# A change to a kernel

A Trainium2 kernel in Tile. Each change is traced through the code before it is run; then its result is given, and at the end why.

## The inputs

From the reference program:

~~~python
D_MODEL = 1024
BATCH = 1
SEQ = 256
DEPTH = 2
CHUNK = 64
D_MIX = D_MODEL
POOL_WINDOWS = (2, 4, 8, 16)
N_POOL_GROUPS = len(POOL_WINDOWS)
D_POOL = D_MIX // 4
POOL_GC = D_POOL // N_POOL_GROUPS
D_SGU = D_MIX // 2
SGU_HEADS = 4
SGU_HD = D_SGU // SGU_HEADS
SGU_BLOCK = 128
D_CONV = D_MIX - D_POOL - D_SGU
CONV_W = 3
D_IN = D_POOL + 2 * D_SGU + 3 * D_CONV
SPLITS = (D_POOL, D_POOL + D_SGU, D_POOL + 2 * D_SGU, D_POOL + 2 * D_SGU + D_CONV, D_POOL + 2 * D_SGU + 2 * D_CONV)
D_FF = (7 * D_MODEL) // 2
N_EXPERTS = 8
TOP_K = 2
N_DENSE = (DEPTH + 1) // 2
N_MOE = DEPTH // 2
EPS = 1e-6
kernel_name = "hybrid_pool_sgu_shortconv_moe"
_drawn_inputs = setup_inputs
def setup_inputs(seed: int = 0) -> dict:
    key = jax.random.key(seed)
    ks = jax.random.split(key, 24)
    def nrm(k, shape, scale):
        return jax.random.normal(k, shape, jnp.float32) * scale
    return {
        "x": nrm(ks[0], (BATCH, SEQ, D_MODEL), 1.0),
        "norm1_g": 1.0 + nrm(ks[1], (DEPTH, D_MODEL), 0.05),
        "w_in": nrm(ks[2], (DEPTH, D_MODEL, D_IN), D_MODEL ** -0.5),
        "pool_w": nrm(ks[3], (DEPTH, N_POOL_GROUPS, POOL_GC, POOL_GC), POOL_GC ** -0.5),
        "pool_scale": 1.0 + nrm(ks[4], (DEPTH, D_POOL), 0.1),
        "sgu_ln_g": 1.0 + nrm(ks[5], (DEPTH, D_SGU), 0.05),
        "sgu_ln_b": nrm(ks[6], (DEPTH, D_SGU), 0.02),
        "sgu_w": nrm(ks[7], (DEPTH, SGU_HEADS, SGU_BLOCK, SGU_BLOCK), SGU_BLOCK ** -0.5),
        "sgu_b": 1.0 + nrm(ks[8], (DEPTH, SGU_HEADS, SGU_BLOCK), 0.05),
        "conv_w": nrm(ks[9], (DEPTH, CONV_W, D_CONV), CONV_W ** -0.5),
        "group_g": 1.0 + nrm(ks[10], (DEPTH, D_MIX), 0.05),
        "w_out": nrm(ks[11], (DEPTH, D_MIX, D_MODEL), D_MIX ** -0.5),
        "norm2_g": 1.0 + nrm(ks[12], (DEPTH, D_MODEL), 0.05),
        "ffn_w_gate": nrm(ks[13], (N_DENSE, D_MODEL, D_FF), D_MODEL ** -0.5),
        "ffn_w_up": nrm(ks[14], (N_DENSE, D_MODEL, D_FF), D_MODEL ** -0.5),
        "ffn_w_down": nrm(ks[15], (N_DENSE, D_FF, D_MODEL), D_FF ** -0.5),
        "router_w": nrm(ks[16], (N_MOE, D_MODEL, N_EXPERTS), D_MODEL ** -0.5),
        "router_b": nrm(ks[17], (N_MOE, N_EXPERTS), 0.01),
        "moe_w_gate": nrm(ks[18], (N_MOE, N_EXPERTS, D_MODEL, D_FF), D_MODEL ** -0.5),
        "moe_w_up": nrm(ks[19], (N_MOE, N_EXPERTS, D_MODEL, D_FF), D_MODEL ** -0.5),
        "moe_w_down": nrm(ks[20], (N_MOE, N_EXPERTS, D_FF, D_MODEL), D_FF ** -0.5),
        "final_g": 1.0 + nrm(ks[21], (D_MODEL,), 0.05),
    }
def setup_inputs(seed=0):
    import zlib
    import numpy as np
    out = dict(_drawn_inputs(seed))
    spreads = {}
    factors = {'sgu_ln_b': 3.386, 'router_b': 4.577}
    for name, (base, spread) in spreads.items():
        noise = np.random.default_rng([zlib.crc32(name.encode()), seed]).standard_normal(out[name].shape)
        drawn = base * np.exp(spread * noise) if base else spread * noise
        out[name] = __import__('jax').numpy.asarray(drawn.astype(out[name].dtype))
    for name, factor in factors.items():
        out[name] = (out[name] * factor).astype(out[name].dtype)
    return out
~~~

## The kernel

This version passes the check below. Parts that the changes do not touch are left out, as marked.

~~~python
from contextlib import ExitStack
import concourse.bass as bass
import concourse.tile as tile
from concourse import mybir
from concourse._compat import with_exitstack
F32 = mybir.dt.float32
F32R = mybir.dt.float32r
BF16 = mybir.dt.bfloat16
I32 = mybir.dt.int32
AF = mybir.ActivationFunctionType
ALU = mybir.AluOpType
AX = mybir.AxisListType
PSUM = bass.MemoryType.PSUM
P = 128
D = 1024
T = 256
NB = T // P
KD = D // P
FF = 3584
NPAN = FF // 512
NE = 8
EPS = 1e-6
PAD = 16
OFF = 1000.0
NEG = -3.0e38
C_PS, C_CW, C_GA, C_GC, C_SB, C_RW = 0, 4, 16, 20, 24, 32
# ... lines 27 to 39 stand in the diff
    mxs = ExitStack()
    mx = mxs.enter_context(tc.tile_pool(name="mx", bufs=1))
    ps = ctx.enter_context(tc.tile_pool(name="ps", bufs=4, space=PSUM))
    def bank(tag, name):
        return ps.tile([P, 512], F32, tag=tag, name=name)
    order = []
    def add_mixer(l):
        order.extend(w_in[l * 8 + i] for i in range(8))
# ... lines 48 to 62 stand in the diff
        for kind, e, n in steps:
            src = {"G": g, "U": u, "D": d}[kind]
            order.extend(src[(e * NPAN + n) * 2 + i] for i in range(2))
    dense_steps, moe_steps = panel_steps(1), panel_steps(NE)
    add_mixer(0)
    add_ffn(dense_steps, w_gate, w_up, w_down)
    add_mixer(1)
    moe0 = 2 * len(order)
    add_ffn(moe_steps, m_gate, m_up, m_down)
# ... lines 72 to 91 stand in the diff
    def w_conv(j, eng=None):
        while pos[1] < min(j, 2 * NW):
# ... lines 94 to 114 stand in the diff
            w_conv(i + NWC)
        h, lo = conv.pop(i)
        return (h.rearrange("p (k n) -> p k n", k=k), lo.rearrange("p (k n) -> p k n", k=k))
    def group(k, n):
        first = pos[2]
        w_conv(first + NWC)
        return [piece(k, True) for _ in range(n)]
    def release(chain, n=NWC):
        with ExitStack() as st:
            for ins in chain:
                st.enter_context(tc.issue_after(ins.ins))
            w_conv(min(pos[2] + NWC, pos[1] + n))
    def mm3(o, xh, xl, wh, wl, start, stop):
        nc.tensor.matmul(o, xh, wh, start=start, stop=False)
        nc.tensor.matmul(o, xl, wh, start=False, stop=False)
        nc.tensor.matmul(o, xh, wl, start=False, stop=stop)
    xs = cst.tile([P, NB, D], F32, name="xs")
    con = cst.tile([P, N_CON], F32, name="con")
    par = cst.tile([P, C_WS], F32, name="par")
    rcnt = mx.tile([P, 2, T], F32, name="rcnt")
    wsT = mx.tile([P, 2, 4, P], F32, name="wsT")
    nc.sync.dma_start(xs[:, 0, :512], x[:P, :512])
    nc.scalar.dma_start(con[:, :P], consts[:, :P])
    nc.scalar.dma_start(par, params[:, :C_WS])
    w_dma(1, lambda: nc.sync.dma_start(xs[:, 0, 512:], x[:P, 512:]))
    nc.sync.dma_start(xs[:, 1], x[P:])
    w_dma(2)
    w_dma(4)
    nc.sync.dma_start(wsT, params[:, C_WS:].rearrange("p (l h i) -> p l h i", l=2, h=4))
    nc.sync.dma_start(con[:, P:], consts[:, P:K_RC])
    nc.sync.dma_start(rcnt, consts[:, K_RC:].rearrange("p (c t) -> p c t", c=2))
    def load_rows(l, eng):
        lnr = mx.tile([P, D], F32, tag="lnr", name=f"lnr{l}")
        eng.dma_start(lnr, rows[l].partition_broadcast(P))
        gbr = mx.tile([P, 512], F32, tag="gbr", name=f"gbr{l}")
        eng.dma_start(gbr, rows_s[l].partition_broadcast(P))
        return lnr, gbr
# ... lines 152 to 157 stand in the diff
    mhalf = cst.tile([P, 2], F32, name="mhalf")
    nc.vector.memset(mhalf, -0.5)
    nc.scalar.copy(mhalf[:, 1:2], mhalf[:, 0:1])
    ones_b = cst.tile([P, P], BF16, name="ones_b")
    nc.vector.memset(ones_b, 1.0)
    tri_b = cst.tile([P, P], BF16, name="tri_b")
    rwg = cst.tile([P, KD, NE], F32, name="rwg")
    def load_rest():
        nc.vector.tensor_copy(tri_b, con[:, K_TRI:K_TRI + P])
        nc.gpsimd.memset(wsT[64:, :, :, :64], 0.0)
        nc.vector.tensor_tensor(scg, par[:, C_PS:C_PS + 4], par[:, C_GA:C_GA + 4], op=ALU.mult)
        nc.vector.tensor_tensor(rwg, par[:, C_RW:C_RW + 64].rearrange("p (k e) -> p k e", k=KD),
                                par[:, C_N2 + 8:C_N2 + 16].unsqueeze(2).to_broadcast([P, KD, NE]), op=ALU.mult)
# ... lines 171 to 176 left out
    rb_t = cst.tile([P, NE], F32, name="rb_t")
    nc.gpsimd.dma_start(rb_t, rb.partition_broadcast(P))
    scg = cst.tile([P, 4], F32, name="scg")
    apad = mx.tile([P, 2, PAD + T], F32, name="apad")
    nc.gpsimd.memset(apad[:, :, :PAD], 0.0)
    s_t = mx.tile([P, 2, PAD + T], F32, name="s_t")
    nc.gpsimd.memset(s_t[:, :, :PAD], 0.0)
    t_t = mx.tile([P, 2, PAD + T], F32, name="t_t")
    nc.gpsimd.memset(t_t[:, :, :PAD], 0.0)
# ... lines 186 to 192 stand in the diff
        return (r, i) if ins else r
    last_junk = []
    def stats(b, nm, ins=False):
        junk = t2(f"junk{nm}{b}", BF16)
        last_junk[:] = [junk]
        ss = [col(f"ss{nm}{b}{i}") for i in range(2)]
        for i in range(2):
            q = slice(i * 512, (i + 1) * 512)
            nc.scalar.activation(junk, xs[:, b, q], AF.Square, scale=1.0 / 32.0, accum_out=ss[i])
        tot = col(f"tot{nm}{b}")
        nc.vector.scalar_tensor_tensor(tot, ss[0], EPS, ss[1], op0=ALU.add, op1=ALU.add)
        if ins:
            return (tot, *rstd_of(tot, f"rs{nm}{b}", True))
        return tot, rstd_of(tot, f"rs{nm}{b}")
    def transpose4(src, i, nm, tag="mm"):
        pt = bank(tag, f"tr{nm}")
        for c in range(4):
            nc.tensor.transpose(pt[:, c * P:(c + 1) * P], src[:, (i * 4 + c) * P:(i * 4 + c + 1) * P], ident)
        return pt
    def split(hi, lo, pt):
        return (nc.scalar.copy(hi, pt),
                nc.vector.tensor_tensor(lo, pt, hi.bitcast(F32), op=ALU.subtract))
    def big(name, dt=F32R):
        return sb.tile([P, KD, T], dt, tag="big", name=name, bufs=4)
# ... lines 217 to 228 left out
    def token_products(acc, hT, lT, groups, between=None):
        k0 = 0
        for gi, n in enumerate(groups):
            ws = group(2, n) if n > 1 else [piece(2)]
            for b in range(NB):
                tk = slice(b * P, (b + 1) * P)
                for j in range(2 * n):
                    kk = k0 + j
                    wh, wl = ws[j // 2]
# ... lines 238 to 241 left out
    def channel_products(acc, hT, lT):
        for c in range(2):
            wh, wl = piece(8)
# ... lines 245 to 260 left out
    def mixer(l, hT, lT, tots, rss, after):
        def token_panel(nm, tag):
            acc = [bank(tag, f"{nm}{l}{b}") for b in range(NB)]
            token_products(acc, hT, lT, (3, 1) if nm == "v" else (1, 1, 1, 1))
            return acc
        def channel_panel(nm, tag="mm"):
# ... lines 267 to 272 left out
        pv = token_panel("v", "dn")
# ... lines 274 to 289 left out
        pu = token_panel("u", "mm")
        us = []
# ... lines 292 to 346 left out
        for b in range(NB):
            pt = transpose4(ybs[b], 0, f"yb{l}{b}", "dn").rearrange("p (c t) -> p c t", c=4)
# ... lines 349 to 352 left out
        py = bank("dn", f"py{l}").rearrange("p (c t) -> p c t", c=2)
# ... lines 354 to 383 left out
        def project(acc, b, k, w, first, last):
            wh, wl = w
            tk = slice(b * P, (b + 1) * P)
            for n in range(2):
                q = slice(n * 512, (n + 1) * 512)
                mm3(acc[b][n], yT[:, k, tk], yTl[:, k, tk], wh[:, 0, q], wl[:, 0, q], first, last)
        def project_out(acc, b, r):
            for n in range(2):
                q = slice(n * 512, (n + 1) * 512)
                nc.vector.scalar_tensor_tensor(xs[:, b, q], acc[b][n], r[b], xs[:, b, q], op0=ALU.mult, op1=ALU.add)
        def accs(tag, nm):
            return [[bank(tag, f"o{nm}{l}{b}{n}") for n in range(2)] for b in range(NB)]
        ab = accs("dn", "b")
# ... lines 397 to 403 left out
        rc_s = group_rstd(sqc, "c")
        aa = accs("mm", "a")
        w = piece(1)
        for b in range(NB):
            project(aa, b, 0, w, True, False)
# ... lines 409 to 415 stand in the diff
            project(aa, b, 1, ws[0], False, True)
            with tc.high_priority():
                project_out(aa, b, ra_s)
            project(ac, b, 6, ws[1], True, False)
            project(ac, b, 7, ws[2], False, True)
# ... lines 421 to 425 left out
            elif b == 0:
                release(ch, 1)
    def dense_ffn(hT, lT, rss, after):
        gact, hTs, acc = {}, {}, {}
# ... lines 430 to 432 left out
        for kind, e, n in dense_steps:
            last = n == NPAN - 1
            if kind == "G" and n == 0:
                pp = [bank("mm", f"G0{b}") for b in range(NB)]
                token_products(pp, hT, lT, (3, 1))
                gs = []
                for b in range(NB):
                    gt = t2(f"sg0{b}")
# ... lines 441 to 443 left out
            elif kind == "G":
                for i in range(2):
                    pp = channel_products(bank("mm", f"G{n}{i}"), hT, lT)
                    gt = t2(f"sg{n}{i}")
# ... lines 448 to 450 left out
            elif kind == "U":
                for i in range(2):
                    pp = channel_products(bank("mm", f"U{n}{i}"), hT, lT)
                    if n == 0:
                        pt = bank("mm", f"gT{i}")
# ... lines 456 to 459 left out
                        gt = t2(f"sgT{i}")
                        nc.vector.tensor_tensor(v(gt), v(pt), rB, op=ALU.mult)
                    else:
                        gt = gact.pop((n, i))
                        nc.gpsimd.tensor_tensor(v(gt), v(gt), rB, op=ALU.mult)
                    nc.vector.tensor_tensor(gt, gt, pp, op=ALU.mult)
                    hh, hl = t2(f"hh{n}{i}", F32R), t2(f"hl{n}{i}", F32R)
                    split(hh, hl, gt)
                    hTs[n, i] = (v(hh), v(hl))
            else:
                if n == 0:
                    for b in range(NB):
                        for i in range(2):
                            acc[b, i] = bank("dn", f"dn{b}{i}")
                k0 = 0
                for g in (1, 3) if last else (1, 1, 1, 1):
                    ws = group(1, g) if g > 1 else [piece(1)]
                    for b in range(NB):
                        tk = slice(b * P, (b + 1) * P)
                        for j, (wh, wl) in enumerate(ws):
                            hh, hl = hTs[n, (k0 + j) // 2]
                            c = (k0 + j) % 2
                            for i in range(2):
                                q = slice(i * 512, (i + 1) * 512)
                                mm3(acc[b, i], hh[:, c, tk], hl[:, c, tk], wh[:, 0, q], wl[:, 0, q],
                                    n == 0 and k0 + j == 0, last and k0 + j == 3)
                        if last and k0 > 0:
                            with tc.high_priority():
                                for i in range(2):
                                    q = slice(i * 512, (i + 1) * 512)
# ... lines 490 to 497 stand in the diff
    selb = cst.tile([P, NB, NE], BF16, name="selb")
    rsx = cst.tile([P, NB, 2], F32R, name="rsx")
    last_pow = []
    def route_block(b, xh, xl):
        pts = [transpose4(xs[:, b], i, f"r{b}{i}") for i in range(2)]
        xT = []
        for i in range(2):
            t = t2(f"rT{b}{i}")
            if i == 0:
                nc.scalar.copy(t, pts[i])
            else:
                nc.vector.tensor_copy(t, pts[i])
            xT.append(t.rearrange("p (c t) -> p c t", c=4))
        _, rs, pw = stats(b, "r", True)
        plt = bank("mm", f"plt{b}")
        for k in range(KD):
            nc.tensor.matmul(plt[:NE, :P], rwg[:, k], xT[k // 4][:, k % 4], start=k == 0, stop=k == KD - 1)
        lt = sb.tile([NE, P], F32, tag="lt", name=f"lt{b}")
        nc.vector.tensor_copy(lt, plt[:NE, :P])
        plb = bank("mm", f"plb{b}")
        nc.tensor.transpose(plb[:, :NE], lt, ident[:NE, :NE])
        nc.vector.scalar_tensor_tensor(lg[:, b], plb[:, :NE], rs, rb_t, op0=ALU.mult, op1=ALU.add)
        li = lg[:, b].unsqueeze(1).to_broadcast([P, NE, NE])
        lj = lg[:, b].unsqueeze(2).to_broadcast([P, NE, NE])
        gt = sb.tile([P, NE, NE], F32, tag="r64", name=f"r_gt{b}", bufs=2)
        eq = sb.tile([P, NE, NE], F32, tag="r64", name=f"r_eq{b}", bufs=2)
        nc.vector.tensor_tensor(gt, li, lj, op=ALU.is_gt)
        nc.vector.tensor_tensor(eq, li, lj, op=ALU.is_equal)
        nc.vector.tensor_tensor(eq, eq, tri8, op=ALU.mult)
        nc.vector.tensor_tensor(gt, gt, eq, op=ALU.add)
        nc.vector.tensor_reduce(rank[:, b].unsqueeze(2), gt, axis=AX.X, op=ALU.add)
        v = nc.vector.tensor_scalar(selb[:, b], rank[:, b], 1.5, None, op0=ALU.is_lt)
        last_pow[:] = [pw]
        a = nc.scalar.copy(xh[:, b], xs[:, b])
        with tc.issue_after(pw.ins):
            nc.gpsimd.tensor_tensor(xl[:, b], xs[:, b], xh[:, b].bitcast(F32), op=ALU.subtract)
        nc.vector.tensor_copy(rsx[:, b, 0:1], rs)
        nc.vector.tensor_tensor(rsx[:, b, 1:2], rs, rsx[:, b, 0:1].bitcast(F32), op=ALU.subtract)
        return a, v
    def keep_warm(n):
        pw = bank("dn", "warm")
        for _ in range(n):
            nc.tensor.matmul(pw, ones_b, last_junk[0], start=True, stop=True)
    def route_slots():
        pr = bank("mm", "prank")
        nc.tensor.matmul(pr[:, 0:8], tri_b, selb[:, 0], start=True, stop=True)
        nc.tensor.matmul(pr[:, 8:16], ones_b, selb[:, 0], start=True, stop=False)
# ... lines 545 to 552 stand in the diff
            return cst.tile([P, NB, NE], F32, name=name)
        def s1(name):
            return cst.tile([P, NB, 1], F32, name=name)
        tmp, hot = s8("r_tmp"), [s8("r_o0"), s8("r_o1")]
        mx = [s1("r_m0"), s1("r_m1")]
        for r in range(2):
            nc.vector.tensor_scalar(hot[r], rank, float(r), None, op0=ALU.is_equal)
            nc.vector.tensor_tensor(tmp, hot[r], lg, op=ALU.mult)
            nc.vector.tensor_reduce(mx[r], tmp, axis=AX.X, op=ALU.add)
        ex, den, p1, p2 = s1("r_ex"), s1("r_den"), s1("r_p1"), s1("r_p2")
        nc.vector.tensor_tensor(ex, mx[1], mx[0], op=ALU.subtract)
        nc.scalar.activation(ex, ex, AF.Exp)
# ... lines 565 to 596 stand in the diff
            for b in range(NB):
                r = S[:, b].rearrange("p j t -> p (j t)")
# ... lines 599 to 718 stand in the diff
        for b in range(NB):
            t = t2(f"xf{nm}{b}")
            nc.gpsimd.tensor_tensor(t, xs[:, b, q[0]], fin_row[0], op=ALU.mult)
            xg.append(t)
        junk = [t2(f"fj{nm}{i}", BF16) for i in range(2)]
        ss = [[col(f"fs{nm}{b}{i}") for i in range(2)] for b in range(NB)]
        for i in range(2):
            for b in range(NB):
                nc.scalar.activation(junk[i], xs[:, b, q[i]], AF.Square, scale=1.0 / 32.0, accum_out=ss[b][i])
        rs = []
        for b in range(NB):
            tot = col(f"ft{nm}{b}")
            nc.vector.scalar_tensor_tensor(tot, ss[b][0], EPS, ss[b][1], op0=ALU.add, op1=ALU.add)
            rs.append(rstd_of(tot, f"fr{nm}{b}"))
        for b in range(NB):
            o = [t2(f"o{nm}{b}{i}") for i in range(2)]
            nc.scalar.activation(o[0], xg[b], AF.Copy, scale=rs[b])
            nc.vector.scalar_tensor_tensor(o[1], xs[:, b, q[1]], rs[b], fin_row[1], op0=ALU.mult, op1=ALU.mult)
            for i in range(2):
                (nc.scalar if i else nc.sync).dma_start(out[b * P:(b + 1) * P, q[i]], o[i])
# ... lines 739 to 761 stand in the diff
                    return res
                for n in range(NPAN):
                    pp = []
                    for wsrc in (m_gate, m_up):
                        pq = bank("mm", f"vp{e}{n}")
                        pp.append(pq)
                        for kh in range(2):
                            ws = conv3(wsrc[(e * NPAN + n) * 2 + kh], 2)
# ... lines 770 to 779 stand in the diff
                    split(hh, hl, pt)
                    for kb in range(2):
                        halves = e == NE - 1 and n == NPAN - 1
                        ws = conv3(m_down[(e * NPAN + n) * 2 + kb], 2 if halves else 1)
                        for j in range(4):
                            kk, i = (j, kb) if halves else (kb * 2 + j // 2, j % 2)
# ... lines 786 to 792 stand in the diff
        st = {}
        def after(b):
            with tc.high_priority():
                ch = scaled_T(b, nm, c0, hT, lT)
# ... lines 797 to 801 left out
    hT, lT, st, after = entry("a", C_N1)
# ... lines 803 to 809 left out
    hT, lT, st, _ = nxt
    nxt = entry("c", C_N1 + 8)
    dense_ffn(hT, lT, of(st, 1), nxt[3])
    hT, lT, st, _ = nxt
    xh = sb.tile([P, NB, D], F32R, tag="big", name="xh", bufs=4)
    xl = sb.tile([P, NB, D], F32R, tag="big", name="xl", bufs=4)
# ... lines 816 to 820 left out
    with tc.high_priority():
        pr = route_slots()
# ... lines 823 to 827 left out
def kernel(**inputs):
# ... lines 829 to 833 left out
    def up_blocks(w):
        n, _, c = w.shape
        a = w.reshape(n, 2, 4, P, c // 512, 512).transpose(0, 4, 1, 3, 2, 5)
        return cc(a).reshape(-1, P, 2048)
    def down_blocks(w):
        n, r, _ = w.shape
# ... lines 840 to 844 left out
    parts = []
    for l in range(2):
        w = wi[l]
        parts += [up_blocks(w[None, :, 768:1280]), up_blocks(w[None, :, 256:768])]
        parts += [col_blocks(w[:, s:s + 256]) for s in (0, 1536, 1792, 1280)]
    par = np.zeros((P, N_PAR), np.float32)
    for l in range(2):
        for c in range(2):
            q = slice(c * P, (c + 1) * P)
# ... lines 854 to 858 left out
        par[:, C_SB + l * 4:C_SB + l * 4 + 4] = f["sgu_b"][l].T
    for c0, nm in ((C_N1, "norm1_g"), (C_N2, "norm2_g")):
        par[:, c0:c0 + 16] = f[nm].reshape(2, KD, P).transpose(2, 0, 1).reshape(P, 16)
    par[:, C_RW:C_RW + 64] = f["router_w"][0].reshape(KD, P, NE).transpose(1, 0, 2).reshape(P, 64)
    par[:, C_WS:] = f["sgu_w"].transpose(3, 0, 1, 2).reshape(P, -1)
    con = np.zeros((P, N_CON + 2 * T), np.float32)
    con[:, K_ID:K_ID + P] = np.eye(P)
# ... lines 866 to 871 stand in the diff
            con[h * 64:(h + 1) * 64, K_RC + c * T:K_RC + (c + 1) * T] = 1.0 / np.minimum(np.arange(T) + 1, win)
    ff_gate, ff_up = (np.concatenate([col_blocks(f[n][0, :, c:c + 256]) for c in range(0, FF, 256)])
                      for n in ("ffn_w_gate", "ffn_w_up"))
    ff_gate[:2] = up_blocks(f["ffn_w_gate"][:, :, :512])
    m_down = down_blocks(f["moe_w_down"][0])
    m_down[-2:] = cc(f["moe_w_down"][0, -1, -512:].reshape(4, P, 2, 512).transpose(2, 1, 0, 3)).reshape(2, P, 2048)
    arrays = {
        "x": f["x"].reshape(T, D),
        "rows": np.stack([np.concatenate([f["sgu_ln_g"][l], f["sgu_ln_b"][l]]) for l in range(2)]
# ... lines 881 to 883 left out
        "consts": con,
        "pool_w": f["pool_w"],
        "rb": f["router_b"][0],
        "w_in": np.concatenate(parts),
# ... lines 888 to 897 left out
    args = [nc.dram_tensor(k, v.shape, mybir.dt.from_np(v.dtype), kind="ExternalInput").ap()
            for k, v in arrays.items()]
    args.append(nc.dram_tensor("out_0_dram", (T, D), F32, kind="ExternalOutput").ap())
# ... lines 901 to 904 left out
~~~

## The check

Each version is built for the chip and then run in the instruction-level simulator with its race detector on. The run must end, and the outputs must be finite and agree with the reference within bounds. A version can fail by a data race, a semaphore race, a deadlock, NaN or inf, wrong values, a read of memory that it has not written, or a refusal by the build. The simulator fills memory that was never written with NaN and refuses most reads of bytes that still belong to an earlier tile. Tile gives a tile its slot at its first write; tiles of one tag take their slots in the order in which the code first writes them, while other ready work may be reordered; a deadlock over slots is found when the kernel is built.

## Change 1, to the kernel above

~~~diff
--- before.py
+++ after.py
@@ -27,13 +27,13 @@
 C_N1, C_N2 = 96, 112
 C_WS = 128
 N_PAR = C_WS + 2 * 4 * P
-K_ID, K_IO, K_TRI, K_T8, K_RC = 0, P, 2 * P, 3 * P, 3 * P + 64
+K_ID, K_IO, K_TRI, K_T8, K_SW, K_RC = 0, P, 2 * P, 3 * P, 3 * P + 64, 4 * P + 64
 N_CON = K_RC
 @with_exitstack
 def trunk_kernel(ctx, tc, x, rows, rows_s, params, consts, pool_w, rb,
                  w_in, w_out, w_gate, w_up, w_down, m_gate, m_up, m_down, out):
     nc = tc.nc
-    NRAW, NWC, NXT = 11, 4, 3
+    NRAW, NWC, NWH = 7, 5, 8
     cst = ctx.enter_context(tc.tile_pool(name="cst", bufs=1))
     wp = ctx.enter_context(tc.tile_pool(name="wp", bufs=2))
     sb = ctx.enter_context(tc.tile_pool(name="sb", bufs=2))
@@ -48,15 +48,19 @@
         order.extend(w_out[l * 4 + i] for i in (1, 2, 0, 3))
     def panel_steps(n_exp):
         steps = []
-        flat = [(e, n) for e in range(n_exp) for n in range(NPAN)]
+        if n_exp == 1:
+            flat = [(0, n) for n in range(NPAN)]
+        else:
+            flat = [(2 * p + j, n) for p in range(n_exp // 2) for n in range(NPAN) for j in range(2)]
         for i, (e, n) in enumerate(flat):
             last = i == len(flat) - 1
             steps.append(("G", e, n))
-            if not last and i > 0:
+            if n_exp == 1 and not last and i > 0:
                 steps.append(("D",) + flat[i - 1])
             steps.append(("U", e, n))
+            if i > 0 and (last or n_exp > 1):
+                steps.append(("D",) + flat[i - 1])
             if last:
-                steps.append(("D",) + flat[i - 1])
                 steps.append(("D", e, n))
         return steps
     def add_ffn(steps, g, u, d):
@@ -72,20 +76,30 @@
     NW = len(order)
     extra = []
     HALF = (0, 2 * NW - 1)
-    raws, conv, pos = {}, {}, [0, 0, 0]
+    raws, conv, pos, slots = {}, {}, [0, 0, 0], {}
+    def raw_tag(i):
+        if extra:
+            j = i - extra[1]
+            if j < 2:
+                return "xo", 2
+            if (j - 2) % (NRAW + 1) == 0 and i < NW - 30:
+                return "rx", 1
+        return "raw", NRAW
     def w_dma(j, between=None):
         while pos[0] < min(j, NW):
             i = pos[0]
-            raws.pop(i - NRAW - NXT - 4, None)
-            if extra and (i < extra[1] + NXT or (i - extra[1] - NXT) % (NRAW + NXT - 1) >= NRAW):
-                t = extra[0].tile([P, 2048], F32, tag="raw2", name=f"raw{i}", bufs=NXT)
-            else:
-                t = wp.tile([P, 2048], F32, tag="raw", name=f"raw{i}", bufs=NRAW)
+            tag, bufs = raw_tag(i)
+            held = slots.setdefault(tag, [])
+            if len(held) >= bufs and 2 * (held[-bufs] + 1) > pos[1]:
+                return
+            held.append(i)
+            pool = wp if tag == "raw" else extra[0]
+            t = pool.tile([P, 2048], F32, tag=tag, name=f"raw{i}", bufs=bufs)
             parts = 2 if i == 0 else 4 if i == NW - 1 else 1
-            for j in range(parts):
-                q = slice(j * 2048 // parts, (j + 1) * 2048 // parts)
+            for j2 in range(parts):
+                q = slice(j2 * 2048 // parts, (j2 + 1) * 2048 // parts)
                 nc.sync.dma_start(t[:, q], order[i][:, q])
-                if between and j == 0:
+                if between and j2 == 0:
                     between()
             raws[i] = t
             pos[0] += 1
@@ -94,21 +108,23 @@
             i = pos[1]
             w_dma(i // 2 + 1)
             r = raws[i // 2][:, (i % 2) * 1024:(i % 2 + 1) * 1024]
-            h = wp.tile([P, 1024], F32R, tag="wh", name=f"wh{i}", bufs=NWC)
+            h = wp.tile([P, 1024], F32R, tag="wh", name=f"wh{i}", bufs=NWH)
             lo = wp.tile([P, 1024], F32R, tag="wl", name=f"wl{i}", bufs=NWC)
             for q in [slice(0, 512), slice(512, 1024)] if i in HALF else [slice(0, 1024)]:
                 nc.scalar.copy(h[:, q], r[:, q])
             e = eng or nc.vector
-            cut = 704 if i >= 2 * NW - 4 else 704 if moe0 <= i < moe0 + 24 else 1024
+            cut = 704 if i >= 2 * NW - 4 else 1024
             e.tensor_tensor(lo[:, :cut], r[:, :cut], h[:, :cut].bitcast(F32), op=ALU.subtract)
             if cut < 1024:
                 nc.gpsimd.tensor_tensor(lo[:, cut:], r[:, cut:], h[:, cut:].bitcast(F32), op=ALU.subtract)
             conv[i] = (h, lo)
             pos[1] += 1
+            if i % 2:
+                del raws[i // 2], r
     def piece(k, hold=False):
         i = pos[2]
         pos[2] += 1
-        w_dma(i // 2 + NRAW + (NXT if extra else 0))
+        w_dma(NW)
         if hold:
             assert i < pos[1]
         else:
@@ -152,6 +168,7 @@
     mix_rows = [load_rows(0, nc.sync)]
     ident = con[:, K_ID:K_ID + P]
     iotam = con[:, K_IO:K_IO + P]
+    swap = con[:, K_SW:K_SW + P]
     tri8 = con[:, K_T8:K_T8 + 64].rearrange("p (j i) -> p j i", j=8)
     ones = mx.tile([P, P], F32, name="ones")
     nc.vector.memset(ones, 1.0)
@@ -186,7 +203,7 @@
     def col(name):
         return sb.tile([P, 1], F32, tag="col", name=name, bufs=24)
     def t2(name, dt=F32):
-        return sb.tile([P, 512], dt, tag="t2", name=name, bufs=6)
+        return sb.tile([P, 512], dt, tag="t2", name=name, bufs=10)
     def rstd_of(ms, name, ins=False):
         r = col(name)
         i = nc.gpsimd.tensor_tensor(r, ms, mhalf[:, :1], op=ALU.pow)
@@ -409,7 +426,7 @@
         if l == 1:
             mxs.close()
             extra[:] = [ctx.enter_context(tc.tile_pool(name="wx", bufs=1)), pos[0]]
-            w_dma(pos[2] // 2 + NRAW + NXT)
+            w_dma(NW)
         ws = group(1, 3)
         ac = accs("dn", "c")
         for b in range(NB):
@@ -490,8 +507,12 @@
                                     nc.vector.tensor_tensor(xs[:, b, q], acc[b, i], xs[:, b, q], op=ALU.add)
                             release(after(b))
                     k0 += g
-    posm = cst.tile([P, NB, NE], F32, name="posm")
-    comb = cst.tile([P, NB, NE], F32, name="comb")
+    posm = cst.tile([P, NB, NE, 2], F32, name="posm")
+    combx = cst.tile([P, NB, NE, 2], F32R, name="combx")
+    light = cst.tile([P, NE], F32, name="light")
+    heavy = cst.tile([P, NE], F32, name="heavy")
+    nlight = cst.tile([P, NE], F32, name="nlight")
+    cnti = cst.tile([P, NE], I32, name="cnti")
     cmax = cst.tile([P, 1], I32, name="cmax")
     lg = cst.tile([P, NB, NE], F32, name="lg")
     rank = cst.tile([P, NB, NE], F32, name="rank")
@@ -545,8 +566,11 @@
         nc.tensor.matmul(pr[:, 8:16], tri_b, selb[:, 1], start=False, stop=True)
         nc.tensor.matmul(pr[:, 16:24], ones_b, selb[:, 0], start=True, stop=False)
         nc.tensor.matmul(pr[:, 16:24], ones_b, selb[:, 1], start=False, stop=True)
-        nc.vector.scalar_tensor_tensor(posm, selb, -OFF, pr[:, :16].rearrange("p (b e) -> p b e", b=NB),
+        nc.vector.tensor_scalar(light, pr[:, 16:24], 64.5, None, op0=ALU.is_lt)
+        nc.vector.scalar_tensor_tensor(posm[:, :, :, 0], selb, -OFF, pr[:, :16].rearrange("p (b e) -> p b e", b=NB),
                                        op0=ALU.mult, op1=ALU.add)
+        nc.vector.scalar_tensor_tensor(posm[:, :, :, 1], light.unsqueeze(1).to_broadcast([P, NB, NE]), 64.0,
+                                       posm[:, :, :, 0], op0=ALU.mult, op1=ALU.add)
         return pr
     def route_rest(pr):
         def s8(name):
@@ -565,32 +589,45 @@
         nc.vector.tensor_scalar(den, ex, 1.0, None, op0=ALU.add)
         nc.vector.reciprocal(p1, den)
         nc.vector.tensor_tensor(p2, ex, p1, op=ALU.mult)
+        comb = s8("r_comb")
         nc.vector.tensor_tensor(comb, hot[0], p1.to_broadcast([P, NB, NE]), op=ALU.mult)
         nc.vector.tensor_tensor(tmp, hot[1], p2.to_broadcast([P, NB, NE]), op=ALU.mult)
         nc.vector.tensor_tensor(comb, comb, tmp, op=ALU.add)
+        nc.vector.tensor_copy(combx[:, :, :, 0], comb)
+        nc.vector.tensor_tensor(combx[:, :, :, 1], comb, combx[:, :, :, 0].bitcast(F32), op=ALU.subtract)
         cm = cst.tile([P, 1], F32, name="r_cm")
         nc.vector.tensor_reduce(cm, pr[:, 16:24], axis=AX.X, op=ALU.max)
         nc.vector.tensor_copy(cmax, cm)
-    def one_hot(p, iot, nm):
+    def one_hot(p, nm):
         S = sb.tile([P, NB, 2, P], F32R, tag="S", name=f"S{nm}{p}", bufs=1)
-        for b in range(NB):
-            for j in range(2):
-                e = 2 * p + j
-                nc.vector.tensor_scalar(S[:, b, j], iot, posm[:, b, e:e + 1], None, op0=ALU.is_equal)
+        io = iotam.rearrange("p (h t) -> p h t", h=2).unsqueeze(1).to_broadcast([P, 2, 2, 64])
+        for b in range(NB):
+            nc.vector.tensor_tensor(S[:, b].rearrange("p j (h t) -> p j h t", h=2), io,
+                                    posm[:, b, 2 * p:2 * p + 2].unsqueeze(3).to_broadcast([P, 2, 2, 64]),
+                                    op=ALU.is_equal)
         return S
-    def one_hot_T(S, j, nm):
-        ST = sb.tile([P, NB, P], F32R, tag="ST", name=f"ST{nm}", bufs=3)
+    def one_hot_T(S, e, nm):
+        j = e % 2
+        ST = sb.tile([P, NB, P], F32R, tag="ST", name=f"ST{nm}", bufs=4)
         pst = bank("mm", f"pst{nm}")
         for b in range(NB):
             nc.tensor.transpose(pst[:, b * P:(b + 1) * P], S[:, b, j].bitcast(F32), ident)
         for b in range(NB):
             nc.tensor.matmul(pst[:, T:T + 2], S[:, b, j], rsx[:, b], start=b == 0, stop=b == 1)
+        for b in range(NB):
+            nc.tensor.matmul(pst[:, T + 2:T + 4], S[:, b, j], combx[:, b, e], start=b == 0, stop=b == 1)
         nc.scalar.copy(ST, pst[:, :T].rearrange("p (b t) -> p b t", b=NB))
-        rh, rs = col(f"rh{nm}"), sb.tile([P, 1], F32, tag="rsl", name=f"rsl{nm}", bufs=4)
-        nc.vector.tensor_copy(rh, pst[:, T:T + 1])
-        nc.vector.tensor_tensor(rs, rh, pst[:, T + 1:T + 2], op=ALU.add)
-        return ST, rs
-    def gather(S, xh, xl, i, xts, nm, tag="mm"):
+        pv = pst[:, T:T + 4].rearrange("p (s h) -> p s h", h=2)
+        rh = sb.tile([P, 2], F32, tag="rh", name=f"rh{nm}", bufs=2)
+        rs = sb.tile([P, 2], F32, tag="rsl", name=f"rsl{nm}", bufs=4)
+        nc.vector.tensor_copy(rh, pv[:, :, 0])
+        nc.vector.tensor_tensor(rs, rh, pv[:, :, 1], op=ALU.add)
+        et = sb.tile([P, P], F32, tag="et", name=f"et{nm}", bufs=1)
+        nc.vector.scalar_tensor_tensor(et, swap, light[:, e:e + 1], ident, op0=ALU.mult, op1=ALU.add)
+        E = sb.tile([P, P], F32, tag="E", name=f"E{nm}", bufs=4)
+        nc.vector.tensor_scalar(E, et, rs[:, :1], None, op0=ALU.mult)
+        return ST, rs, E
+    def gather(S, xh, xl, i, X, nm, tag="mm"):
         px = bank(tag, f"px{nm}{i}").rearrange("p (c j t) -> p c j t", c=2, j=2)
         for c in range(2):
             q = slice((i * 2 + c) * P, (i * 2 + c + 1) * P)
@@ -599,120 +636,173 @@
                 o = px[:, c].rearrange("p j t -> p (j t)")
                 nc.tensor.matmul(o, xh[:, b, q], r, start=b == 0, stop=False)
                 nc.tensor.matmul(o, xl[:, b, q], r, start=False, stop=b == 1)
-        jobs = [(c, j) for j in range(2) for c in range(2)]
-        for c, j in jobs:
+        for c in range(2):
             g = par[:, C_N2 + 8 + i * 2 + c:C_N2 + 9 + i * 2 + c]
-            nc.scalar.activation(xts[j][:, 0, i * 2 + c], px[:, c, j], AF.Copy, scale=g)
-        for c, j in jobs:
+            nc.scalar.activation(X[0][:, i * 2 + c], px[:, c], AF.Copy, scale=g)
+        for c in range(2):
             g = par[:, C_N2 + 8 + i * 2 + c:C_N2 + 9 + i * 2 + c]
-            nc.vector.scalar_tensor_tensor(xts[j][:, 1, i * 2 + c], px[:, c, j], g,
-                                           xts[j][:, 0, i * 2 + c].bitcast(F32), op0=ALU.mult, op1=ALU.subtract)
-    def xt_tile(e, nm):
-        if e % 3 == 2:
-            return extra[0].tile([P, 2, KD, P], F32R, tag="raw2", name=f"xt{nm}{e}", bufs=NXT)
-        return sb.tile([P, 2, KD, P], F32R, tag="big", name=f"xt{nm}{e}", bufs=4)
-    def y_split(acc, i, nm):
+            nc.vector.scalar_tensor_tensor(X[1][:, i * 2 + c], px[:, c], g,
+                                           X[0][:, i * 2 + c].bitcast(F32), op0=ALU.mult, op1=ALU.subtract)
+    def fold(X, e):
+        q = (slice(None), slice(None), e % 2, slice(64, P))
+        nc.scalar.activation(X[0][q], X[0][q].bitcast(F32), AF.Copy, scale=heavy[:, e:e + 1])
+        nc.vector.scalar_tensor_tensor(X[0][q], X[1][q].bitcast(F32), light[:, e:e + 1], X[0][q].bitcast(F32),
+                                       op0=ALU.mult, op1=ALU.add)
+    def x_tiles(p, nm):
+        if p % 2 and nm == "e":
+            return [extra[0].tile([P, KD, 2, P], F32R, tag="xo", name=f"x{nm}{p}{i}", bufs=2) for i in range(2)]
+        return [sb.tile([P, KD, 2, P], F32R, tag="big", name=f"x{nm}{p}{i}", bufs=4) for i in range(2)]
+    def y_split(acc, rs, i, nm):
         yh, yl = t2(f"yh{nm}{i}", F32R), t2(f"yl{nm}{i}", F32R)
-        split(yh, yl, acc)
+        nc.scalar.activation(yh, acc, AF.Copy, scale=rs[:, 1:2])
+        nc.vector.scalar_tensor_tensor(yl, acc, rs[:, 1:2], yh.bitcast(F32), op0=ALU.mult, op1=ALU.subtract)
         return yh, yl
-    def scatter(e, y, i, ST, nm):
+    def scatter(ys, i, nm):
         q = slice(i * 512, (i + 1) * 512)
         for b in range(NB):
             po = bank("mm", f"po{nm}{b}{i}")
-            nc.tensor.matmul(po, ST[:, b], y[0], start=True, stop=False)
-            nc.tensor.matmul(po, ST[:, b], y[1], start=False, stop=True)
-            nc.vector.scalar_tensor_tensor(xs[:, b, q], po, comb[:, b, e:e + 1], xs[:, b, q],
-                                           op0=ALU.mult, op1=ALU.add)
+            for m, (ST, y) in enumerate(ys):
+                nc.tensor.matmul(po, ST[:, b], y[0], start=m == 0, stop=False)
+                nc.tensor.matmul(po, ST[:, b], y[1], start=False, stop=m == len(ys) - 1)
+            nc.vector.tensor_tensor(xs[:, b, q], po, xs[:, b, q], op=ALU.add)
     fin_row = []
     def moe(xh, xl, pr):
-        gact, hs, hTs, acc, ye = {}, {}, {}, {}, {}
-        xt, ST, rs, Sp = {}, {}, {}, {}
-        def trans(e, n):
-            pt = transpose4(hs.pop((e, n)), 0, f"e{e}{n}")
+        gs, us, hTs, acc = {}, {}, {}, {}
+        X, ST, rs, E, Sp, cnt = {}, {}, {}, {}, {}, {}
+        def turn(e, n):
+            g, u = gs.pop((e, n)), us.pop((e, n))
+            pg, pu = bank("mm", f"gt{e}{n}"), bank("mm", f"ut{e}{n}")
+            for src, o in ((g, pg), (u, pu)):
+                for c in range(4):
+                    q = slice(c * P, (c + 1) * P)
+                    nc.tensor.matmul(o[:, q], src[:, q], E[e], start=True, stop=True)
+            sg, ht = t2(f"esg{e}{n}"), t2(f"eh{e}{n}")
+            nc.scalar.activation(sg, pg, AF.Silu)
+            nc.vector.tensor_tensor(ht, pu, sg, op=ALU.mult)
             hh = t2(f"ehh{e}{n}", F32R).rearrange("p (c t) -> p c t", c=4)
             hl = t2(f"ehl{e}{n}", F32R).rearrange("p (c t) -> p c t", c=4)
-            split(hh, hl, pt.rearrange("p (c t) -> p c t", c=4))
+            h = ht.rearrange("p (c t) -> p c t", c=4)
+            split(hh, hl, h)
+            nc.vector.scalar_tensor_tensor(hh[:, :, 64:], hh[:, :, 64:].bitcast(F32), nlight[:, e:e + 1], h[:, :, 64:],
+                                           op0=ALU.mult, op1=ALU.add)
             hTs[e, n] = (hh, hl)
         def begin(p):
-            Sp[p] = one_hot(p, iotam, "e")
+            Sp[p] = one_hot(p, "e")
+            X[p] = x_tiles(p, "e")
+        def chunks(p, i):
+            gather(Sp[p], xh, xl, i, X[p], f"e{p}", "mm" if p else "dn")
+        def rest(p):
             for e in (2 * p, 2 * p + 1):
-                xt[e] = xt_tile(e, "e")
-        def chunks(p, i):
-            gather(Sp[p], xh, xl, i, (xt[2 * p], xt[2 * p + 1]), f"e{p}", "mm" if p else "dn")
-        def rest(p):
-            for j in range(2):
-                ST[2 * p + j], rs[2 * p + j] = one_hot_T(Sp[p], j, f"e{p}{j}")
+                ST[e], rs[e], E[e] = one_hot_T(Sp[p], e, f"e{e}")
+        def both(e, i):
+            return lambda: [(ST[m], y_split(acc[m][i], rs[m], i, f"e{m}")) for m in (e, e + 1)]
+        def early(ys):
+            r = ys()
+            return lambda: r
+        def third(e, todo):
+            with tc.If(cnt[e] > 64):
+                for o, a, w in todo:
+                    nc.tensor.matmul(o, a, w, start=False, stop=False)
+        mm = nc.tensor.matmul
         with tc.high_priority():
             begin(0)
             for i in range(4):
                 chunks(0, i)
+            nc.vector.tensor_scalar(heavy, light, -1.0, 1.0, op0=ALU.mult, op1=ALU.add)
+            nc.vector.tensor_copy(cnti, pr[:, 16:24])
+            for e in range(2):
+                fold(X[0], e)
+        nc.vector.tensor_scalar(nlight, light, -1.0, None, op0=ALU.mult)
+        for e in range(NE):
+            cnt[e] = nc.values_load(cnti[0:1, e:e + 1], engines=[mybir.EngineType.PE], min_val=0, max_val=T)
         prev = None
+        ready = []
         for kind, e, n in moe_steps:
+            p, j = e // 2, e % 2
             final = e == NE - 1 and n == NPAN - 1
             if kind in "GU":
                 pp = bank("mm", f"{kind}e{e}{n}")
+                todo = []
                 for kh in range(4):
                     wh, wl = piece(2)
                     for k in range(2):
-                        kk = kh * 2 + k
-                        mm3(pp, xt[e][:, 0, kk], xt[e][:, 1, kk], wh[:, k], wl[:, k], kk == 0, kk == KD - 1)
-                    if kh == 1 and prev is None:
+                        mm(pp, X[p][0][:, kh * 2 + k, j], wh[:, k], start=kh + k == 0, stop=False)
+                        todo.append((pp, X[p][1][:, kh * 2 + k, j], wh[:, k]))
+                    for k in range(1 if kh == 3 else 2):
+                        mm(pp, X[p][0][:, kh * 2 + k, j], wl[:, k], start=False, stop=False)
+                    if kh == 1:
+                        if kind == "G" and prev is not None:
+                            turn(*prev)
+                        if ready:
+                            (i, ys), more = ready[0], ready[1:]
+                            scatter(ys(), i, f"e{e}")
+                            ready = [(i2, early(y2)) for i2, y2 in more]
+                third(e, todo)
+                mm(pp, X[p][0][:, KD - 1, j], wl[:, 1], start=False, stop=True)
+                t = t2(f"e{kind}{e}{n}")
+                nc.scalar.copy(t, pp)
+                if kind == "G":
+                    gs[e, n] = t
+                    if j == 1 and p + 1 < NE // 2 and n >= 1:
+                        if n == 1:
+                            begin(p + 1)
+                        elif n < 6:
+                            chunks(p + 1, n - 2)
+                        else:
+                            for e2 in (e + 1, e + 2):
+                                fold(X[p + 1], e2)
+                            rest(p + 1)
+                    if e == NE - 1 and n == 5:
+                        fin = extra[0].tile([P, D], F32, tag="rx", name="fin", bufs=1)
+                        nc.scalar.dma_start(fin, rows[2].partition_broadcast(P))
+                        fin_row[:] = [fin[:, :512], fin[:, 512:]]
+                else:
+                    us[e, n] = t
+                    if e == 0 and n == 0:
+                        route_rest(pr)
                         rest(0)
-                    if kh == 1 and kind == "G" and prev is not None:
-                        trans(*prev)
-                if kind == "G" and e == NE - 2 and n == 3:
-                    fin = extra[0].tile([P, D], F32, tag="raw2", name="fin", bufs=NXT)
-                    nc.scalar.dma_start(fin, rows[2].partition_broadcast(P))
-                    fin_row[:] = [fin[:, :512], fin[:, 512:]]
-                if kind == "G" and e == 0 and n == 4:
-                    route_rest(pr)
-                if kind == "G":
-                    gt = t2(f"esg{e}{n}")
-                    nc.scalar.activation(gt, pp, AF.Silu, scale=rs[e])
-                    gact[e, n] = gt
-                    if e % 2 == 1 and e + 1 < NE and n >= 1:
-                        p = (e + 1) // 2
-                        if n == 1:
-                            begin(p)
-                        elif n < 6:
-                            chunks(p, n - 2)
-                        else:
-                            rest(p)
-                    if n == 1 and e > 0:
-                        for i in range(2):
-                            scatter(e - 1, ye.pop((e - 1, i)), i, ST[e - 1], f"e{e - 1}")
-                else:
-                    ht = t2(f"eh{e}{n}")
-                    nc.vector.scalar_tensor_tensor(ht, pp, rs[e], gact.pop((e, n)), op0=ALU.mult, op1=ALU.mult)
-                    hs[e, n] = ht
                     prev = (e, n)
                 continue
             if n == 0:
                 acc[e] = [bank("dn", f"edn{e}{i}") for i in range(2)]
-            if final:
-                trans(e, n)
             hh, hl = hTs.pop((e, n))
             if final:
-                ys = []
                 for i in range(2):
-                    for j in range(2):
+                    todo = []
+                    for j2 in range(2):
                         wh, wl = piece(2)
                         for k in range(2):
-                            kk = j * 2 + k
-                            mm3(acc[e][i], hh[:, kk], hl[:, kk], wh[:, k], wl[:, k], False, kk == 3)
-                    ys.append(y_split(acc[e][i], i, f"e{e}"))
-                for i in range(2):
-                    scatter(e, ys[i], i, ST[e], f"e{e}")
+                            kk = j2 * 2 + k
+                            mm(acc[e][i], hh[:, kk], wh[:, k], start=False, stop=False)
+                            todo.append((acc[e][i], hl[:, kk], wh[:, k]))
+                        for k in range(2 - j2):
+                            mm(acc[e][i], hh[:, j2 * 2 + k], wl[:, k], start=False, stop=False)
+                    third(e, todo)
+                    mm(acc[e][i], hh[:, 3], wl[:, 1], start=False, stop=True)
+                    ready.append((i, [(ST[e], y_split(acc[e][i], rs[e], i, f"e{e}"))]))
+                for i, ys in ready:
+                    scatter(ys, i, "l")
                 continue
+            todo = []
             for kk in range(4):
                 wh, wl = piece(1)
                 for i in range(2):
                     q = slice(i * 512, (i + 1) * 512)
-                    mm3(acc[e][i], hh[:, kk], hl[:, kk], wh[:, 0, q], wl[:, 0, q],
-                        n == 0 and kk == 0, n == NPAN - 1 and kk == 3)
-            if n == NPAN - 1:
+                    mm(acc[e][i], hh[:, kk], wh[:, 0, q], start=n == 0 and kk == 0, stop=False)
+                    todo.append((acc[e][i], hl[:, kk], wh[:, 0, q]))
+                if kk < 3:
+                    for i in range(2):
+                        mm(acc[e][i], hh[:, kk], wl[:, 0, i * 512:(i + 1) * 512], start=False, stop=False)
+                if kk == 1 and e == NE - 2 and n == NPAN - 1:
+                    turn(*prev)
+            third(e, todo)
+            for i in range(2):
+                mm(acc[e][i], hh[:, 3], wl[:, 0, i * 512:(i + 1) * 512], start=False, stop=n == NPAN - 1)
+            if n == NPAN - 1 and j == 1:
+                ready = [(0, early(both(e - 1, 0))), (1, both(e - 1, 1))]
+            elif n == NPAN - 1 and e == NE - 2:
                 for i in range(2):
-                    ye[e, i] = y_split(acc[e][i], i, f"e{e}")
+                    scatter([(ST[e], y_split(acc[e][i], rs[e], i, f"e{e}"))], i, f"e{e}")
     def finish(nm):
         q = [slice(i * 512, (i + 1) * 512) for i in range(2)]
         xg = []
@@ -739,23 +829,21 @@
     def overflow(xh, xl):
         cm = nc.values_load(cmax[0:1, 0:1], min_val=0, max_val=T)
         with tc.If(cm > P):
-            iot2 = cst.tile([P, P], F32, name="iot2")
-            nc.vector.tensor_scalar(iot2, iotam, float(P), None, op0=ALU.add)
+            nc.vector.tensor_scalar(posm, posm, -float(P), None, op0=ALU.add)
             for e in range(NE):
                 if e % 2 == 0:
-                    S = one_hot(e // 2, iot2, "v")
-                    xts = [xt_tile(e + j, "v") for j in range(2)]
+                    S = one_hot(e // 2, "v")
+                    X = x_tiles(e // 2, "v")
                     for i in range(4):
-                        gather(S, xh, xl, i, xts, f"v{e}")
-                xt = xts[e % 2]
-                ST, rs = one_hot_T(S, e % 2, f"v{e}")
+                        gather(S, xh, xl, i, X, f"v{e}")
+                ST, rs, _ = one_hot_T(S, e, f"v{e}")
                 acc = [bank("dn", f"vdn{e}{i}") for i in range(2)]
                 def conv3(src, k):
                     r = wp.tile([P, 2048], F32, tag="raw", name="vraw", bufs=NRAW)
                     nc.sync.dma_start(r, src)
                     res = []
                     for i in range(2):
-                        h = wp.tile([P, 1024], F32R, tag="wh", name="vwh", bufs=NWC)
+                        h = wp.tile([P, 1024], F32R, tag="wh", name="vwh", bufs=NWH)
                         lo = wp.tile([P, 1024], F32R, tag="wl", name="vwl", bufs=NWC)
                         split(h, lo, r[:, i * 1024:(i + 1) * 1024])
                         res.append((h.rearrange("p (k n) -> p k n", k=k), lo.rearrange("p (k n) -> p k n", k=k)))
@@ -770,10 +858,10 @@
                             for k in range(4):
                                 kk = kh * 4 + k
                                 h, lo = ws[k // 2]
-                                mm3(pq, xt[:, 0, kk], xt[:, 1, kk], h[:, k % 2], lo[:, k % 2], kk == 0, kk == KD - 1)
+                                mm3(pq, X[0][:, kk, e % 2], X[1][:, kk, e % 2], h[:, k % 2], lo[:, k % 2], kk == 0, kk == KD - 1)
                     gt, ht = t2(f"vsg{e}{n}"), t2(f"vh{e}{n}")
-                    nc.scalar.activation(gt, pp[0], AF.Silu, scale=rs)
-                    nc.vector.scalar_tensor_tensor(ht, pp[1], rs, gt, op0=ALU.mult, op1=ALU.mult)
+                    nc.scalar.activation(gt, pp[0], AF.Silu, scale=rs[:, :1])
+                    nc.vector.scalar_tensor_tensor(ht, pp[1], rs[:, :1], gt, op0=ALU.mult, op1=ALU.mult)
                     pt = transpose4(ht, 0, f"v{e}{n}").rearrange("p (c t) -> p c t", c=4)
                     hh = t2(f"vhh{e}{n}", F32R).rearrange("p (c t) -> p c t", c=4)
                     hl = t2(f"vhl{e}{n}", F32R).rearrange("p (c t) -> p c t", c=4)
@@ -786,7 +874,7 @@
                             h, lo = (t[:, j % 2] if halves else t[:, 0, i * 512:(i + 1) * 512] for t in ws[j // 2])
                             mm3(acc[i], hh[:, kk], hl[:, kk], h, lo, n == 0 and kk == 0, n == NPAN - 1 and kk == 3)
                 for i in range(2):
-                    scatter(e, y_split(acc[i], i, f"v{e}"), i, ST, f"v{e}")
+                    scatter([(ST, y_split(acc[i], rs, i, f"v{e}"))], i, f"v{e}")
             finish("v")
     def entry(nm, c0):
         hT, lT = big(f"hT{nm}"), big(f"lT{nm}")
@@ -866,6 +954,7 @@
     con[:, K_IO:K_IO + P] = np.arange(P) - OFF
     con[:, K_T8:K_T8 + 64] = np.tril(np.ones((8, 8)), -1).reshape(1, 64)
     con[:, K_TRI:K_TRI + P] = np.triu(np.ones((P, P)), 1)
+    con[:, K_SW:K_SW + P] = np.roll(np.eye(P), 64, axis=1)
     for c in range(2):
         for h in range(2):
             win = 2 ** (1 + c * 2 + h)
~~~

### Trace

1. Hunks in order.
- Constants: `K_SW` = 448, `K_RC` = `N_CON` = 576; `NRAW` 11→7, `NWC` 4→5, new `NWH` = 8.
- `panel_steps`: MoE steps interleave experts 2p, 2p+1 per panel; D of the previous entry follows U.
- `raw_tag`/`w_dma`: tags `xo` (2 slots), `rx` (1), `raw` (7); early return on an unconverted holder.
- `w_conv`: `wh` gets 8 slots, `wl` 5; `raws` entry deleted.
- `piece`, and the `l == 1` site: `w_dma(NW)`.
- `swap` view; `t2` 6→10 slots.
- New `posm[...,2]`, `combx`, `light`, `heavy`, `nlight`, `cnti`; `route_slots` and `route_rest` fill some of them.
- `one_hot`, `one_hot_T` (`rh`, `rsl`, `et`, `E`, `pst[:, T+2:T+4]`), `gather`, `fold`, `x_tiles`, `y_split`, `scatter`.
- `moe`: `turn`, `third` under `tc.If`, reordered loop, `fin` on `rx`.
- `overflow` adapted; host fills `K_SW`.

2. SBUF, per partition, printed tags only. Before: raw 88 + wh 16 + wl 16 + t2 12 + raw2 24 = 156 KiB. After: raw 56 + wh 32 + wl 20 + t2 20 + xo 16 + rx 8 = 152 KiB (`fin` is 4 KiB inside the 8 KiB `rx` slot). New small tags: ST +1 KiB, et 0.5, E 2, con +0.5, `cst` tiles below 1 KiB. The MoE-phase sum moves by under 1 KiB, and the phase before `mxs.close()` falls from 132 to about 132 (128 plus 4). The full total cannot be formed from the printed lines, so no refusal follows from them.

3. `w_dma`. Does a raw tile wait on a slot whose readers come later in program order? `2 * (held[-bufs] + 1) > pos[1]` returns unless both halves of the holder are converted. In `w_conv`, `w_dma(i // 2 + 1)` needs block i//2 while every earlier block is converted, so the return cannot starve it. Block count: 12 + 42 + 12 + 336 = 402 = NW. `rx` is used below block 372. The last pair starts at 66 + 252 = 318, six blocks per entry; `fin` at (7,5) is entry 11, near block 382. The last `rx` tile is long converted, so `fin` gets its slot.

4. `wh` lifetime. In G/U, `todo` holds four `wh` tiles i..i+3 until `third`. `piece` at i+3 runs `w_conv(i + NWC)`, writing up to index i+7: eight live tiles, `NWH` = 8. Index i+8 is first written in the next step, after the `If`. For `wl`, five slots cover i+3..i+7, and `wl` of i+2 has been read by then. The read after `third` is `wl[:, 1]` of i+3, still held. D has the same count. This is tight but fits.

5. First writes. `light` is written in `route_slots` before `posm[...,1]` reads it. `heavy` and `cnti` precede `fold` and `values_load`; `nlight` precedes the first `turn`. `combx` comes from `route_rest` at U(0,0), directly before `rest(0)`; the first `turn` is in G(1,0), after it. `swap` arrives with `con[:, P:]` from `consts[:, P:K_RC]`. `pr` holds an `mm` bank until `route_rest`; G(0,0) and U(0,0) take two more, and `chunks(0)` uses `dn`. `cmax` is still written.

6. Selection. `iotam` is slot − 1000, `posm0` is pos − 1000 for selected tokens and a value ≥ 0 otherwise, which never matches. Half h=0 compares slots 0..63 with `posm0`; h=1 compares slots 64..127 with `posm1` = `posm0` + 64·light. A light expert appears in slots s and s+64; a heavy one has positions 0..127 once. `fold` turns slots 64..127 of `X[0]` into `X[1]` for light experts and keeps them for heavy ones. `light` is count < 64.5 and `third` runs on count > 64: exact complements.

7. Arithmetic, light expert. G rows s and s+64 are hi·W and lo·W. `turn` computes out[ff,t] = Σ g[s,ff]·E[s,t], with E[s,:] = (ident + swap)[s,:]·rs[s]; `rs` is equal at s and s+64, so both columns hold the scaled sum. After `split`, `hh[:, :, 64:]` = h − hh, the low part. D yields rows hi·Wd and lo·Wd, `y_split` scales both by the same comb, and `ST`, with ones at both slots, adds them in `scatter`. Heavy: E is diagonal, `nlight` is zero so the upper `hh` is rewritten from h, and `third` adds the low·wh products. The sums match the reference.

8. PSUM flags. In `pst` the second group's `start=True` clears the bank's written-bits after the first group has finished. The Trainium skill, "PSUM — Partial Sum Buffer", says this clears bits and not data, and warns only about a group still open; none is. `turn` uses four closed groups per bank. `rs` takes one PSUM input, `ht` one. The last matmul of each chain is outside the `If`, with `stop=True`.

9. PSUM slots. `dn`: acc[0], acc[1] fill four. Order at the seam: D(0,6), G(2,0), U(2,0), D(1,6), G(3,0), U(3,0), D(2,0). After D(1,6), `early` splits half 0 of both; G(3,0) scatters half 0 at kh=1 and `early` splits half 1; U(3,0) scatters it. All four banks are read before D(2,0). `mm`: `pp` plus `pg`, `pu` is three; `pg` frees after Silu, so `po` finds the fourth and the next. `chunks` and `rest` run after `pp` is copied.

10. `t2`, ten slots. Steady state in G: gs, us, hh and hl of the pending D, then sg, ht, hh, hl: eight. Seam, G(3,0) kh=1: `hTs` is empty after D(1,6), four y tiles, gs and us of (2,0): six; `turn` adds four: ten. gs, us and sg are free by then, half 0 is scattered, four more y tiles enter beside hh and hl: six. The Python name `t` still refers to us(2,0), but its last reader is the `turn` matmul. The tail: D(6,6) turns (7,6) at kk=1 with eight live, then y pairs follow as slots free. No cycle shows.

11. Other tags. `ST`, `rsl`, `E` have four slots, two pairs. `rest(1)` at G(1,6) takes slots three and four; `rest(2)` at G(3,6) needs pair 0's, last read in U(3,0). `S` (one slot) is last read by `rest(p)`, before `begin(p+1)`. `X[1]` on `xo` follows two early raw blocks; `X[2]` on `big` at G(3,1) replaces `X[0]`, last read in U(1,6), beside `xh`, `xl`. `X[3]` replaces `X[1]` at G(5,1). All holders end earlier in program order.

12. Schedule. `moe_steps` and `order` come from the same list, and each step takes four pieces. Every `turn(*prev)` falls in the G before the D that pops it; (7,6) is turned in D(6,6). Experts 6 and 7 scatter separately, and `ready` is empty at the final step. The halved `m_down[-2:]` still belongs to the last step.

13. `overflow`. `posm` − 128 matches positions 128..255 for heavy experts; unselected values stay ≥ −128, above `iotam`'s −873. Light experts match nothing: −1064−1+… at most pos − 1064 ≤ −1001, below slot 64's −936. No `fold` is needed. The call site is left out.

14. Weighing. No printed line leads to a race, an unwritten read or wrong values; Tile supplies the semaphores. The riskiest new access is `third` reading four held `wh` tiles inside a block scheduled as a unit, closed by `bufs=NWH` with lookahead `i + NWC`. The ten-slot `t2` seam and the unformed SBUF total come next. The forecast is a pass.

Verdict before the run: it passes the check (chance of passing: 66 in 100).

### Result

The version passed the check. It also gave the right result on a Trainium2 chip.

## Why change 1 passed

A near version deadlocked:

~~~text
DeadlockException: Deadlock detected!
Tile raw387_13038 (needed by I-13039, InstDMACopy from kernel.py::101) is waiting for a slot of tag 'rx' of pool 'wx' (bufs=1); all of that tag's slots are held by fin_12875.
Tile raw395_13261 (needed by I-13262, InstDMACopy from kernel.py::101) is waiting for a slot of tag 'raw' of pool 'wp' (bufs=7); all of that tag's slots are held by raw388_13056, raw389_13085, raw390_13103, raw391_13131, raw392_13168, raw393_13198, raw394_13216.
If the tiles on a line above must be live at the same time, raise bufs= for their tag or give some of them another tag.
  line 990, in kernel: with tile.TileContext(nc) as tc:
~~~

From that version to this one:

~~~diff
--- before.py
+++ after.py
@@ -83,5 +83,5 @@
             if j < 2:
                 return "xo", 2
-            if (j - 2) % (NRAW + 1) == 0 and i < NW - 10:
+            if (j - 2) % (NRAW + 1) == 0 and i < NW - 30:
                 return "rx", 1
         return "raw", NRAW
@@ -753,5 +753,5 @@
                                 fold(X[p + 1], e2)
                             rest(p + 1)
-                    if e == NE - 1 and n == 4:
+                    if e == NE - 1 and n == 5:
                         fin = extra[0].tile([P, D], F32, tag="rx", name="fin", bufs=1)
                         nc.scalar.dma_start(fin, rows[2].partition_broadcast(P))
~~~

The tightest place is tag `rx` (`bufs=1`), shared by weight blocks and `fin`. `fin` is read only in `finish`, after the MoE matmuls, and `slots` in `w_dma` never records it, so the early return cannot see it. The rule, from the code and the message: a one-slot tag passes on only after its holder's last read, so no `rx` weight block may be written after `fin`.

NW is 402, and `rx` blocks lie eight apart: 371, 379, 387. `i < NW - 30` ends them at 371. `fin` follows G(7,5), blocks 382 and 383, when 371 is already converted.

The near version had `NW - 10` (392) and `n == 4`. There `fin` followed G(7,4), blocks 370 and 371, and 387 was still `rx`. Hence `raw387_13038` waits for the slot held by `fin_12875`, whose readers need the matmuls fed by block 387. The wait of `raw395_13261` is likely secondary: blocks 388 to 394 cannot drain behind 387. That deadlock is reported while building, so no program reached a chip.

Either hunk alone: not run. By count, each puts the last `rx` block ahead of `fin`: 371 with the first hunk alone, and 387 with the second alone, because `w_dma(NW)` prefetches 387 once 379 is converted, before the end of G(7,5). The present version also ran correctly on a chip.

The trace in hindsight. Step 3 decided it: `rx` ends below block 372 and `fin` comes near 382. It did not note that `slots` omits `fin`, and step 14 ranked `third` first and did not list this place.

False in step 3: "starts at 66 + 252 = 318". Entry 0 has no D, so the last pair starts at 316; 382 is right.

False in step 10: steady state "eight". The previous D has already consumed its hh and hl when `turn` runs, so six are live.

False in step 11: `X[2]` and `X[3]` do not take their slots at G(3,1) and G(5,1). `begin` only creates them there; their first write is in `chunks`, at G(3,2) and G(5,2). The earlier holders end before either point.

The pass settles the SBUF total, eight `wh` slots and the ten-slot `t2` seam. Step 2 lacked left-out allocations; step 13 lacked the call site, and no message shows that the `overflow` body ran.

To carry over. When a long-lived tile such as `fin` borrows a one-slot tag from a prefetch stream, compute the index of the last stream tile on that tag and confirm that it is written before the long-lived tile. Check also whether the prefetch guard records the borrower.
